# A change to a kernel

A Trainium2 kernel in Tile. Each change is traced through the code before it is run; then its result is given, and at the end why.

## The inputs

From the reference program:

~~~python
D_MODEL = 1024
BATCH = 1
SEQ = 1024
DEPTH = 2
N_EVEN = (DEPTH + 1) // 2
N_ODD = DEPTH // 2
HGRN_DIM = D_MODEL // 2
HGRN_HEAD_DIM = 128
HGRN_HEADS = HGRN_DIM // HGRN_HEAD_DIM
HGRN_CHUNK = 64
S5_DIM = D_MODEL - HGRN_DIM
S5_GROUP = 16
S5_GROUPS = S5_DIM // S5_GROUP
S5_STATE = 64
S5_DT_MIN = 1e-3
S5_DT_MAX = 1e-1
EVEN_IN = 4 * HGRN_DIM + S5_DIM
MLA_HEADS = 8
MLA_Q_RANK = 384
MLA_KV_RANK = 256
MLA_NOPE = 128
MLA_ROPE = 64
MLA_V = 128
MLA_QK = MLA_NOPE + MLA_ROPE
ODD_IN = MLA_Q_RANK + MLA_KV_RANK + MLA_ROPE
ROPE_THETA = 10000.0
Q_BLOCK = 128
D_FF = 2816
CONV_W = 3
EPS = 1e-6
kernel_name = "hybrid_hgrn2_s5_mla_convffn"
~~~

The reference program's inputs, by name, type and shape:

~~~text
x: float32 [1, 1024, 1024]
positions: int32 [1, 1024]
norm_mix_g: float32 [2, 1024]
norm_ffn_g: float32 [2, 1024]
final_norm_g: float32 [1024]
even_w_in: float32 [1, 1024, 2560]
hgrn_lb_logits: float32 [2, 512]
hgrn_norm_g: float32 [1, 512]
s5_a_re: float32 [1, 32, 64]
s5_a_im: float32 [1, 32, 64]
s5_log_dt: float32 [1, 32]
s5_b_re: float32 [1, 32, 64, 16]
s5_b_im: float32 [1, 32, 64, 16]
s5_c_re: float32 [1, 32, 16, 64]
s5_c_im: float32 [1, 32, 16, 64]
s5_d: float32 [1, 512]
s5_w_glu: float32 [1, 512, 512]
s5_b_glu: float32 [1, 512]
even_w_out: float32 [1, 1024, 1024]
odd_w_in: float32 [1, 1024, 704]
mla_q_norm_g: float32 [1, 384]
mla_w_uq: float32 [1, 384, 1536]
mla_kv_norm_g: float32 [1, 256]
mla_w_ukv: float32 [1, 256, 2048]
odd_w_out: float32 [1, 1024, 1024]
ffn_w_in: float32 [2, 1024, 5632]
ffn_conv_w: float32 [2, 3, 2816]
ffn_conv_b: float32 [2, 2816]
ffn_w_out: float32 [2, 2816, 1024]
~~~

## The kernel

This version passes the check below. Parts that the changes do not touch are left out, as marked.

~~~python
import math
from contextlib import ExitStack, contextmanager
import numpy as np
import concourse.bacc as bacc
import concourse.bass as bass
import concourse.tile as tile
from concourse import mybir
from concourse.bass_utils import run_bass_kernel_spmd
from concourse.masks import make_identity
F32 = mybir.dt.float32
F32R = mybir.dt.float32r
BF16 = mybir.dt.bfloat16
# ... lines 13 to 16 left out
P = 128
D = 1024
S = 1024
HALF = 512
KD = D // P
TB = HALF // P
FF = 2816
NF = FF // P
EPS = 1e-6
HG = 512
HEADS = 4
S5C = 8
NCH = S // S5C
GROUPS, STATE, GH = 32, 64, 16
GB = 4
# ... lines 32 to 37 stand in the diff
ROUND = 12582912.0
class Trunk:
    def __init__(self, ctx, tc, a, out):
        self.ctx, self.tc, self.nc, self.a, self.out = ctx, tc, tc.nc, a, out
        pool = lambda **k: ctx.enter_context(tc.tile_pool(reuse_waits="tile", **k))
# ... lines 43 to 64 stand in the diff
        make_identity(nc, self.ident)
        self.ident16 = c.tile([P, P], BF16, name="ident16")
        nc.vector.tensor_copy(self.ident16, self.ident)
        mask = c.tile([P, P], F32, name="mask")
        nc.gpsimd.memset(mask, 0.0)
# ... lines 70 to 74 left out
    def split(self, hi, lo, src, scale=None):
        nc = self.nc
        if scale is None:
            nc.scalar.activation(hi, src, AF.Copy)
            nc.vector.tensor_tensor(out=lo, in0=src, in1=hi.bitcast(F32), op=ALU.subtract)
        else:
            if isinstance(scale, float):
                nc.scalar.activation(hi, src, AF.Copy, scale=scale)
            else:
                nc.scalar.activation(hi, src, AF.Identity, scale=scale)
            nc.vector.scalar_tensor_tensor(
                out=lo, in0=src, scalar=scale, in1=hi.bitcast(F32), op0=ALU.mult, op1=ALU.subtract
            )
    def weight(self, src):
        nc = self.nc
        if len(src.shape) == 4:
            _, k, h, c = src.shape
            n = h * c
            view = lambda t: t[:, : k * n].rearrange("p (k h c) -> p k h c", k=k, h=h)
# ... lines 94 to 102 stand in the diff
        else:
            nc.sync.dma_start(out=view(raw), in_=src)
        self.split(hi[:, : k * n], lo[:, : k * n], raw[:, : k * n])
        v = lambda t: t[:, : k * n].rearrange("p (k n) -> p k n", k=k)
        return v(hi), v(lo)
    def mm3(self, out, l, r, start, stop):
        mm = self.nc.tensor.matmul
        mm(out, l[0], r[0], start=start, stop=False)
        mm(out, l[0], r[1], start=False, stop=False)
        mm(out, l[1], r[0], start=False, stop=stop)
    def rstd(self, ss, n, width, tag="v"):
        nc, sm = self.nc, self.small
        v = sm.tile([P, 16], F32, tag=tag, name="v")[:, :width]
        i = sm.tile([P, 16], I32, tag=tag + "i", name="vi")[:, :width]
        y = sm.tile([P, 16], F32, tag=tag + "y", name="vy")[:, :width]
        t = sm.tile([P, 16], F32, tag=tag + "t", name="vt")[:, :width]
        nc.vector.tensor_scalar(out=v, in0=ss, scalar1=1.0 / n, scalar2=EPS, op0=ALU.mult, op1=ALU.add)
        nc.vector.tensor_scalar(
            out=i, in0=v.bitcast(I32), scalar1=1, scalar2=None, op0=ALU.logical_shift_right
        )
        nc.vector.tensor_scalar(
            out=y.bitcast(I32), in0=i, scalar1=-1, scalar2=0x5F375A86, op0=ALU.mult, op1=ALU.add
        )
        for _ in range(3):
            nc.vector.tensor_tensor(out=t, in0=y, in1=y, op=ALU.mult)
            nc.vector.scalar_tensor_tensor(out=t, in0=t, scalar=-0.5, in1=v, op0=ALU.mult, op1=ALU.mult)
# ... lines 129 to 135 stand in the diff
        nc = self.nc
        hi = self.slot(tags[0], [P, KD, HALF], F32R, name="hn_hi")
        lo = self.slot(tags[1], [P, KD, HALF], F32R, name="hn_lo")
        ss = self.small.tile([P, TB], F32, tag="ss", name="ss")
        for b0 in range(0, TB, batch):
            xs = []
            for t in range(b0, b0 + batch):
                junk = self.small.tile([P, D], F32, tag="xn", name="junk")
                nc.scalar.activation(junk, h[:, t], AF.Square, accum_out=ss[:, t:t + 1])
            r = self.rstd(ss[:, b0:b0 + batch], D, batch)
            for t in range(b0, b0 + batch):
                xn = self.small.tile([P, D], F32, tag="xn", name="xn")
# ... lines 148 to 150 left out
                for q in range(2):
                    ps = self.bank(name="tps", tag="t")
                    for k in range(4):
                        nc.tensor.transpose(
                            ps[:, k * P:(k + 1) * P], xn[:, (4 * q + k) * P:(4 * q + k + 1) * P], self.ident
                        )
                    dst = lambda x: x[:, 4 * q:4 * q + 4, t * P:(t + 1) * P]
# ... lines 158 to 160 left out
        V = self.nc.vector
# ... lines 162 to 165 left out
        V.tensor_scalar(out=r, in0=x, scalar1=-88.0, scalar2=88.7, op0=ALU.max, op1=ALU.min)
        V.tensor_scalar(out=k, in0=r, scalar1=1.0 / math.log(2.0), scalar2=ROUND, op0=ALU.mult, op1=ALU.add)
        V.tensor_scalar(out=k, in0=k, scalar1=ROUND, scalar2=None, op0=ALU.subtract)
# ... lines 169 to 171 left out
        V.tensor_scalar(out=dst, in0=r, scalar1=1.0 / 5040.0, scalar2=None, op0=ALU.mult)
        for c in (1 / 720.0, 1 / 120.0, 1 / 24.0, 1 / 6.0, 0.5, 1.0):
            V.scalar_tensor_tensor(out=dst, in0=dst, scalar=c, in1=r, op0=ALU.add, op1=ALU.mult)
        V.tensor_scalar(out=k, in0=k, scalar1=127.0, scalar2=8388608.0, op0=ALU.add, op1=ALU.mult)
        V.tensor_copy(i, k)
        V.scalar_tensor_tensor(out=dst, in0=dst, scalar=1.0, in1=i.bitcast(F32), op0=ALU.add, op1=ALU.mult)
    def cmul(self, outr, outi, ar, ai, br, bi, t):
        V = self.nc.vector
        V.tensor_tensor(out=outr, in0=ar, in1=br, op=ALU.mult)
        V.tensor_tensor(out=t, in0=ai, in1=bi, op=ALU.mult)
        V.tensor_tensor(out=outr, in0=outr, in1=t, op=ALU.subtract)
        V.tensor_tensor(out=outi, in0=ar, in1=bi, op=ALU.mult)
        V.tensor_tensor(out=t, in0=ai, in1=br, op=ALU.mult)
        V.tensor_tensor(out=outi, in0=outi, in1=t, op=ALU.add)
    def turn_rows(self, src, rows, cols, name):
        ps = self.bank(name=name, tag="t")
        self.nc.tensor.transpose(ps[:cols, :rows], src, self.ident[:rows, :rows])
        return ps[:cols, :rows]
    def s5_setup(self, sp, setup_pool):
        nc, a = self.nc, self.a
        V = nc.vector
        G, H = GROUPS, GH
        st = {}
# ... lines 195 to 203 left out
        st.update(turn=turn, quarter=quarter)
        with setup_pool() as tp:
            tmp = lambda shape, name: tp.tile(shape, F32, name=name, bufs=1)
            cols = {}
            for name in ("a_re", "a_im"):
                rows = tmp([G, P], name + "_rows")
# ... lines 210 to 216 left out
            dt, mag, ang, n, sin, cos, t = (tmp([P, G], x) for x in ("dt", "mag", "ang5", "n5", "sin5", "cos5", "t5"))
# ... lines 218 to 238 left out
            for k in (1, 2, 4):
                lo, hi = slice(1, k + 1), slice(k + 1, 2 * k + 1)
# ... lines 241 to 266 left out
            wide = [P, G, H]
# ... lines 268 to 276 left out
            for dst, order, sc in ((z1, ("c_re", "c_im"), neg), (z2, ("c_im", "c_re"), -1.0)):
                rows = tp.tile([P, 4, P], F32, tag="crows", name="crows", bufs=1)
# ... lines 279 to 300 left out
    def s5_block(self, sp, st, b, u_dram, z_dram, zT):
        nc = self.nc
        V = nc.vector
        gs = slice(GB * b, GB * (b + 1))
        L = S5C
# ... lines 306 to 308 left out
        m, half = b // 2, b % 2
# ... lines 310 to 316 left out
        def power(n, z1, z2, p1, p2, name):
            wide = [P, GB, n, GH]
# ... lines 319 to 328 left out
        ps = self.bank(name="abps", tag="s5")
# ... lines 330 to 350 left out
        V.tensor_tensor(out=ks[:, :, :GH], in0=ks[:, :, :GH], in1=dd, op=ALU.add)
# ... lines 352 to 362 left out
        V.tensor_scalar(out=n, in0=f, scalar1=ROUND, scalar2=ROUND, op0=ALU.add, op1=ALU.subtract)
        V.tensor_tensor(out=f, in0=f, in1=n, op=ALU.subtract)
        sinE = t_(shape3, "sinE")
        nc.scalar.activation(sinE, f, AF.Sin, scale=st["turn"])
# ... lines 367 to 369 left out
        lps = self.bank(name="lsps", tag="s5")
# ... lines 371 to 380 left out
        V.tensor_tensor(out=loc, in0=loc, in1=cosE, op=ALU.mult)
        V.tensor_tensor(out=locs, in0=locs, in1=sinE, op=ALU.mult)
        V.tensor_tensor(out=loc, in0=loc, in1=locs, op=ALU.add)
# ... lines 384 to 390 left out
        V.tensor_tensor(out=w, in0=w, in1=cosE, op=ALU.mult)
        V.tensor_tensor(out=ws, in0=ws, in1=sinE, op=ALU.mult)
        s = t_(shape3, "s")
        V.memset(s[:, :, 0], 0.0)
        V.tensor_tensor(out=s[:, :, 1:], in0=w[:, :, :NCH - 1], in1=ws[:, :, :NCH - 1], op=ALU.subtract)
# ... lines 396 to 402 left out
        V.tensor_scalar(out=q, in0=q, scalar1=0.044715, scalar2=1.0, op0=ALU.mult, op1=ALU.add)
        V.tensor_tensor(out=q, in0=q, in1=y, op=ALU.mult)
        nc.scalar.activation(q, q, AF.Tanh, scale=math.sqrt(2 / math.pi))
        V.scalar_tensor_tensor(out=z, in0=q, scalar=1.0, in1=y, op0=ALU.add, op1=ALU.mult)
# ... lines 407 to 415 left out
        V = nc.vector
        t_ = lambda name: hp.tile([P, HALF], F32, tag="hm", name=name, bufs=6)
        f = t_("f")
        nc.scalar.activation(f, fps, AF.Tanh, scale=0.5)
# ... lines 420 to 422 left out
        V.tensor_scalar(out=kd, in0=f, scalar1=-1.0, scalar2=1.0, op0=ALU.mult, op1=ALU.add)
        V.tensor_copy(d1[:, ::64], f[:, ::64])
        V.memset(f[:, ::64], 0.0)
        V.tensor_tensor_scan(out=e1, data0=f, data1=d1, initial=0.0, op0=ALU.mult, op1=ALU.add)
# ... lines 427 to 429 left out
        V.tensor_tensor(out=kd, in0=kd, in1=inv, op=ALU.mult)
    def hgrn_head(self, hp, hd, kd, qd, el, v, state, first):
        nc = self.nc
        V = nc.vector
# ... lines 434 to 440 left out
        V.tensor_tensor(out=fk[:, 0::2], in0=el[:, 0::2], in1=el[:, 1::2], op=ALU.mult)
# ... lines 442 to 444 left out
        wide = [P, 8, 64]
        V.tensor_tensor(out=c8(qp), in0=c8(qd), in1=fq.unsqueeze(2).to_broadcast(wide), op=ALU.mult)
        V.tensor_tensor(out=c8(k2), in0=c8(kd), in1=fk.unsqueeze(2).to_broadcast(wide), op=ALU.mult)
        aps, tps = self.bank(name="attps", tag="t"), self.bank(name="k2ps", tag="t")
        mm = nc.tensor.matmul
# ... lines 450 to 455 left out
        att, kn = t_("att"), t_("kn2")
# ... lines 457 to 465 left out
        st = t_("st")
        ops = self.bank(name="ohps", tag="t")
# ... lines 468 to 483 left out
        V = nc.vector
        ss = hp.tile([P, TB * HEADS], F32, tag="hss", name="hss")
# ... lines 486 to 491 left out
        V.tensor_tensor(out=v, in0=v, in1=g, op=ALU.mult)
        vv = v.rearrange("p n (h d) -> p (n h) d", d=P)
        V.tensor_tensor(out=vv, in0=vv, in1=r.unsqueeze(2).to_broadcast([P, TB * HEADS, P]), op=ALU.mult)
        for hd in range(HEADS):
# ... lines 496 to 515 left out
        acc = [self.bank(name="tt") for _ in range(TB)]
        for k0 in range(0, KD, 2):
# ... lines 518 to 527 left out
    def even(self, x, hp, s5_pool, y_pool):
        nc, tc, a = self.nc, self.tc, self.a
        V = nc.vector
        w = a["even_w_in"][0]
        g_row = self.gain(a["norm_mix_g"][0:1])
        with tc.high_priority():
            hn = [self.norm_rows(x[0], g_row, batch=1)]
# ... lines 535 to 538 left out
        for m0 in range(0, 4, 2):
            for half in range(2):
                cs = slice(half * 64, half * 64 + 64)
# ... lines 542 to 552 left out
        V.tensor_tensor(out=mx[:, 0], in0=lg[:, 0], in1=lg[:, 1], op=ALU.max)
        V.tensor_tensor(out=lg, in0=lg, in1=mx.to_broadcast([P, 2, HEADS]), op=ALU.subtract)
        self.exp(e, lg, hp, "le")
        V.tensor_tensor(out=lbA, in0=e[:, 0], in1=e[:, 1], op=ALU.add)
        V.reciprocal(lbA, lbA)
        V.tensor_tensor(out=lbB, in0=e[:, 0], in1=lbA, op=ALU.mult)
        V.tensor_scalar(out=lbA, in0=lbB, scalar1=-0.5, scalar2=0.5, op0=ALU.mult, op1=ALU.add)
        V.tensor_tensor(out=lbB, in0=lbB, in1=lbA, op=ALU.add)
# ... lines 561 to 564 left out
        with s5_pool("s5") as tables:
            st = self.s5_setup(tables, lambda: s5_pool("s5_setup"))
            with s5_pool("s5_work") as sp:
# ... lines 568 to 574 left out
                def project(half, step):
# ... lines 576 to 583 left out
                    for h0 in range(0, HEADS, 2):
                        def gates(m, ps):
                            hd = h0 + m
                            el[half, hd] = hp.tile([P, 8], F32, tag="el", name="el", bufs=8)
# ... lines 588 to 613 left out
        with y_pool() as yp:
# ... lines 615 to 622 left out
            for half in range(2):
                hb = self.load_rows(half)
                tiles = [(y[half][:, 0, k], y[half][:, 1, k]) for y in (yb, ya) for k in range(4)]
                rows = a["even_w_out"][0]
# ... lines 627 to 629 left out
    def glu(self, yp, zT):
# ... lines 631 to 634 left out
        for half in range(2):
# ... lines 636 to 642 left out
            for m0 in range(0, 4, 2):
                wt = self.weight(a["s5_w_glu"][0][:, m0 * P:(m0 + 2) * P].rearrange("(k p) n -> p k n", p=P))
# ... lines 645 to 656 left out
    def ffn(self, L, h, pool, after=None):
        nc, tc = self.nc, self.tc
        w_in, w_out = self.a["ffn_w_in"][L], self.a["ffn_w_out"][L]
        taps = self.columns(pool, [self.a["ffn_conv_w"][L][i] for i in range(3)] + [self.a["ffn_conv_b"][L]], NF)
        g_row = self.gain(self.a["norm_ffn_g"][L:L + 1])
        carry = pool.tile([P, NF, 2], F32, name="carry", bufs=1)
        for half in range(2):
            with tc.high_priority():
                hn = self.norm_rows(h[half], g_row)
            for f0, f1 in ((0, 12), (12, NF)):
                g = []
                for f in range(f0, f1, 2):
# ... lines 669 to 671 left out
                    for base in (0, FF):
                        c0 = base + f * P
                        pair = [self.bank(name="au") for _ in range(2)]
                        for kc in range(2):
                            wt = self.weight(
# ... lines 677 to 690 left out
                    for m in range(2):
# ... lines 692 to 694 left out
                        self.split(gt[:, i, 0], gt[:, i, 1], gf)
                        g.append((gt[:, i, 0], gt[:, i, 1]))
                last = after is not None and f1 == NF
                self.project_rows(h[half], g, w_out[f0 * P:f1 * P], after=after if last else None, half=half)
    def conv_gate(self, pool, a, taps, carry, f, half):
# ... lines 700 to 705 left out
        nc.scalar.activation(ax[:, 2:], a, AF.Copy)
# ... lines 707 to 709 left out
        col = lambda i: taps[:, i, f:f + 1]
        nc.vector.tensor_scalar(out=t, in0=ax[:, 2:], scalar1=col(2), scalar2=col(3), op0=ALU.mult, op1=ALU.add)
        for s in (1, 0):
            nc.vector.scalar_tensor_tensor(
                out=t, in0=ax[:, s:s + HALF], scalar=col(s), in1=t, op0=ALU.mult, op1=ALU.add
# ... lines 715 to 726 stand in the diff
                r0 = k0 if not isinstance(w, list) else k0 % 4
                wt = self.weight(rows[r0 * P:(r0 + n) * P, cols].rearrange("(k p) n -> p k n", p=P))
                for t in range(TB):
                    for k in range(n):
                        kk = k0 + k
                        self.mm3(
                            acc[t],
                            [v[:, t * P:(t + 1) * P] for v in x[kk]],
                            [v[:, k] for v in wt],
                            kk == 0, kk == nk - 1,
                        )
            for t in range(TB):
                nc.vector.tensor_tensor(out=h[:, t, cols], in0=h[:, t, cols], in1=acc[t], op=ALU.add)
                if after is not None and col == 1:
                    after(h, half, t)
    def columns(self, pool, rows, n, name="cols"):
        nc = self.nc
        r = len(rows) * n
        assert r <= P
        t = self.small.tile([P, P], F32, tag="rows", name="rows")
        for i, row in enumerate(rows):
            nc.sync.dma_start(out=t[i * n:(i + 1) * n], in_=row.rearrange("(n p) -> n p", p=P))
        ps = self.bank(name="colps", tag="t")
        nc.tensor.transpose(ps[:, :r], t[:r], self.ident[:r, :r])
        c = pool.tile([P, len(rows), n], F32, name=name, bufs=1)
        nc.vector.tensor_copy(c, ps[:, :r].rearrange("p (i n) -> p i n", n=n))
        return c
    def rope_tables(self, pool):
# ... lines 755 to 763 left out
        ps = self.bank(name="posps")
# ... lines 765 to 767 left out
        wide = [P, nb, nf]
        ang, n = (pool.tile(wide, F32, name=x, bufs=1) for x in ("ang", "turns"))
        sin, cos = (pool.tile(wide, F32, name=x, bufs=1) for x in ("sin", "cos"))
        nc.vector.tensor_tensor(
            out=ang, in0=fr.unsqueeze(1).to_broadcast(wide), in1=pos.unsqueeze(2).to_broadcast(wide), op=ALU.mult
        )
        self.reduce(ang, n)
        self.trig(sin, cos, ang, n)
        return cos, sin
    def reduce(self, ang, n):
        V = self.nc.vector
        V.tensor_scalar(out=n, in0=ang, scalar1=1.0 / (2 * math.pi), scalar2=ROUND, op0=ALU.mult, op1=ALU.add)
        V.tensor_scalar(out=n, in0=n, scalar1=ROUND, scalar2=None, op0=ALU.subtract)
        for c in (TWO_PI_HI, TWO_PI_MID, TWO_PI_LO):
            V.scalar_tensor_tensor(out=ang, in0=n, scalar=-c, in1=ang, op0=ALU.mult, op1=ALU.add)
        lim = 3.1415925
        V.tensor_scalar(out=ang, in0=ang, scalar1=lim, scalar2=-lim, op0=ALU.min, op1=ALU.max)
    def trig(self, sin, cos, ang, n):
        nc = self.nc
        V = nc.vector
        nc.scalar.activation(sin, ang, AF.Sin)
        V.scalar_tensor_tensor(out=n, in0=ang, scalar=-1.0, in1=ang, op0=ALU.mult, op1=ALU.max)
# ... lines 790 to 816 stand in the diff
                    tags = ("hn", "hn") if half == 0 else ("h", "g")
                    hn.append(self.norm_rows(h[half], g_row, tags=tags))
                    nc.sync.dma_start(out=spill[half], in_=h[half])
# ... lines 820 to 882 stand in the diff
                    ps.rearrange("p (h c) -> p h c", h=MH),
# ... lines 884 to 895 stand in the diff
                        for k in range(2):
                            tt = t0 + t
                            self.mm3(
                                ps[:, t * 256:(t + 1) * 256],
                                [ck[:, i, k, tt * P:(tt + 1) * P] for i in range(2)],
# ... lines 901 to 941 stand in the diff
            ps = self.bank(name="knps")
            for k in range(2):
# ... lines 944 to 966 stand in the diff
                n = min(HALF, -(-kmax // 256) * 256 - c * HALF)
# ... lines 968 to 978 stand in the diff
                sc.append((ps, min(kmax, (c + 1) * HALF) - c * HALF))
            mx = sm.tile([P, 3], F32, tag="mx", name="mx", bufs=4)
            sv = sm.tile([P, 4], F32, tag="sv", name="sv", bufs=4)
            for c, (ps, n) in enumerate(sc):
                nc.vector.tensor_reduce(out=mx[:, c:c + 1], in_=ps[:, :n], axis=AX.X, op=ALU.max, negate=nch == 1)
# ... lines 984 to 989 left out
            for c, (ps, n) in enumerate(sc):
                nc.scalar.activation(
                    p[:, c * HALF:c * HALF + n], ps[:, :n], AF.Exp, bias=nm, accum_out=sv[:, c:c + 1]
                )
            tot = sv[:, 0:1]
            if nch == 2:
                tot = sv[:, 2:3]
                nc.vector.tensor_tensor(out=tot, in0=sv[:, 0:1], in1=sv[:, 1:2], op=ALU.add)
            nc.vector.reciprocal(out=sv[:, 3:4], in_=tot)
            nc.vector.tensor_scalar(
# ... lines 1000 to 1012 stand in the diff
                    if q is None:
                        off = P
                        nc.gpsimd.memset(hi[:, :P].bitcast(F32), 0.0)
                        nc.gpsimd.memset(lo[:, :P].bitcast(F32), 0.0)
                        continue
                    w = 256 * u + P * v
                    nc.tensor.transpose(ps[:, w:w + P], pb[q][:, kk * P:(kk + 1) * P], self.ident)
            self.split(hi[:, off:], lo[:, off:], ps[:, off:])
            for u, (kk, _) in enumerate(order[j:j + 2]):
                self.mm3(
                    ops[:, :256],
                    [vt[:, x, kk, e * VD:(e + 1) * VD] for x in range(2)],
                    [x[:, 256 * u:256 * u + 256] for x in (hi, lo)],
# ... lines 1026 to 1031 stand in the diff
    def final(self, g_row, pool):
        nc = self.nc
        def after(h, half, t):
            ss = pool.tile([P, 1], F32, tag="fss", name="fss")
            o = pool.tile([P, D], F32, tag="fo", name="o")
            nc.scalar.activation(o, h[:, t], AF.Square, accum_out=ss)
            r = self.rstd(ss, D, 1, "f")
            nc.vector.scalar_tensor_tensor(
                out=o, in0=h[:, t], scalar=r, in1=g_row, op0=ALU.mult, op1=ALU.mult
            )
            t0 = half * HALF + t * P
            nc.sync.dma_start(out=self.out[t0:t0 + P], in_=o)
        return after
    def load_rows(self, half):
        h = self.slot("h", [P, TB, D], name="h")
        for t in range(TB):
            t0 = half * HALF + t * P
            self.nc.sync.dma_start(out=h[:, t], in_=self.a["x"][0, t0:t0 + P])
        return h
def trunk(tc, a, out, parts=("mix0", "ffn0", "mix1", "ffn1")):
    with ExitStack() as ctx:
        T = Trunk(ctx, tc, a, out)
        pool = lambda n: tc.tile_pool(name=n, bufs=2, reuse_waits="tile")
# ... lines 1055 to 1068 stand in the diff
                        tc.nc.sync.dma_start(
                            out=fin, in_=a["final_norm_g"].rearrange("(o d) -> o d", o=1).to_broadcast([P, D])
                        )
                        last = T.final(fin, fp)
                    T.ffn(L, h, fp, after=last)
INS = [
    "x", "positions", "norm_mix_g", "norm_ffn_g", "final_norm_g", "even_w_in", "hgrn_lb_logits",
    "hgrn_norm_g", "s5_a_re", "s5_a_im", "s5_log_dt", "s5_b_re", "s5_b_im", "s5_c_re", "s5_c_im",
    "s5_d", "s5_w_glu", "s5_b_glu", "even_w_out", "odd_w_in", "mla_q_norm_g", "mla_w_uq",
    "mla_kv_norm_g", "mla_w_ukv", "odd_w_out", "ffn_w_in", "ffn_conv_w", "ffn_conv_b", "ffn_w_out",
]
def build(shapes, **kw):
    nc = bacc.Bacc("TRN2", target_bir_lowering=False, num_devices=1, dynamic_dma_scratch_size=1024)
    a = {
        n: nc.dram_tensor(f"in_{n}", list(shapes[n]), I32 if n == "positions" else F32, kind="ExternalInput").ap()
        for n in INS
    }
    out = nc.dram_tensor("trunk_out", [S, D], F32, kind="ExternalOutput").ap()
# ... lines 1087 to 1094 left out
~~~

## The check

Each version is built for the chip and then run in the instruction-level simulator with its race detector on. The run must end, and the outputs must be finite and agree with the reference within bounds. A version can fail by a data race, a semaphore race, a deadlock, NaN or inf, wrong values, a read of memory that it has not written, or a refusal by the build. The simulator fills memory that was never written with NaN and refuses most reads of bytes that still belong to an earlier tile. Tile gives a tile its slot at its first write; tiles of one tag take their slots in the order in which the code first writes them, while other ready work may be reordered; a deadlock over slots is found when the kernel is built.

## Change 1, to the kernel above

~~~diff
--- before.py
+++ after.py
@@ -32,6 +32,8 @@
 QR, KVR, ROPE, NOPE, VD, MH = 384, 256, 64, 128, 128, 8
 QK = NOPE + ROPE
 ORDER = (0, 1, 2, 3)
+AHEAD = 2
+ROPE_LAG = 8
 TWO_PI_HI = 6.28125
 TWO_PI_MID = float(np.float32(2 * math.pi - TWO_PI_HI))
 TWO_PI_LO = float(np.float32(2 * math.pi - TWO_PI_HI - TWO_PI_MID))
@@ -43,22 +45,27 @@
         self.const = pool(name="const", bufs=1)
         self.big = pool(name="big", bufs=7)
         self.small = pool(name="small", bufs=2)
+        self.ps = pool(name="ps", bufs=1, space=bass.MemoryType.PSUM)
         self.constants()
     @contextmanager
-    def weights(self, bufs):
+    def weights(self, bufs, size=1024):
         with self.tc.tile_pool(name="w", bufs=2, reuse_waits="tile") as self.w:
-            self.wb = bufs
+            self.wb, self.wsize = bufs, size
             yield
-    @contextmanager
     def psum(self, **banks):
-        with self.tc.tile_pool(name="ps", bufs=1, space=bass.MemoryType.PSUM, reuse_waits="tile") as self.ps:
-            self.banks = banks
-            yield
+        self.rings, b = {}, 0
+        for tag, n in banks.items():
+            self.rings[tag] = [list(range(b, b + n)), 0]
+            b += n
+        assert b <= 8
     def slot(self, tag, shape, dtype=F32, name="slot"):
         bufs = {"h": 2, "hn": 2, "g": 3}[tag]
         return self.big.tile(shape, dtype, tag=tag, name=name, bufs=bufs)
     def bank(self, name="bank", tag="mm"):
-        return self.ps.tile([P, HALF], F32, tag=tag, name=name, bufs=self.banks[tag])
+        ring = self.rings[tag]
+        b = ring[0][ring[1] % len(ring[0])]
+        ring[1] += 1
+        return self.ps.tile([P, HALF], F32, tag=f"b{b}", name=name, bufs=1)
     def constants(self):
         nc, c = self.nc, self.const
         self.ident = c.tile([P, P], F32, name="ident")
@@ -94,9 +101,9 @@
         else:
             _, k, n = src.shape
             view = lambda t: t[:, : k * n].rearrange("p (k n) -> p k n", k=k)
-        raw = self.w.tile([P, 1024], F32, tag="raw", name="raw", bufs=2 if self.wb < 5 else 3)
-        hi = self.w.tile([P, 1024], F32R, tag="whi", name="whi", bufs=self.wb)
-        lo = self.w.tile([P, 1024], F32R, tag="wlo", name="wlo", bufs=self.wb)
+        raw = self.w.tile([P, self.wsize], F32, tag="raw", name="raw", bufs=2 if self.wb < 5 else 3)
+        hi = self.w.tile([P, self.wsize], F32R, tag="whi", name="whi", bufs=self.wb)
+        lo = self.w.tile([P, self.wsize], F32R, tag="wlo", name="wlo", bufs=self.wb)
         if len(src.shape) == 4:
             for i in range(k):
                 nc.sync.dma_start(out=view(raw)[:, i], in_=src[:, i])
@@ -129,7 +136,7 @@
             nc.vector.scalar_tensor_tensor(out=y, in0=t, scalar=1.5, in1=y, op0=ALU.add, op1=ALU.mult)
         return y
     def gain(self, row):
-        t = self.w.tile([P, D], F32, tag="gain", name="gain", bufs=1)
+        t = self.const.tile([P, D], F32, tag="gain", name="gain", bufs=1)
         self.nc.sync.dma_start(out=t, in_=row.to_broadcast([P, D]))
         return t
     def norm_rows(self, h, g, batch=4, tags=("hn", "hn")):
@@ -715,12 +722,12 @@
             )
         nc.scalar.activation(t, t, AF.Silu)
         return t
-    def project_rows(self, h, x, w, after=None, half=0):
+    def project_rows(self, h, x, w, after=None, half=0, tags=("mm",) * TB):
         nc = self.nc
         nk = len(x)
         for col in range(2):
             cols = slice(col * HALF, (col + 1) * HALF)
-            acc = [self.bank(name="row") for _ in range(TB)]
+            acc = [self.bank(name="row", tag=tag) for tag in tags]
             for k0 in range(0, nk, 2):
                 n = min(2, nk - k0)
                 rows = w if not isinstance(w, list) else w[k0 // 4]
@@ -790,27 +797,32 @@
         V.tensor_scalar(out=ang, in0=n, scalar1=-1.0, scalar2=math.pi / 2, op0=ALU.mult, op1=ALU.add)
         nc.scalar.activation(cos, ang, AF.Sin)
     def rotate(self, pool, dst, src, cos, sin):
-        V = self.nc.vector
-        n = dst.shape[1]
-        x, y = src[:, :, : ROPE // 2], src[:, :, ROPE // 2:]
-        t = pool.tile([P, 8, ROPE // 2], F32, tag="rot", name="rot")[:, :n]
-        for o, u, v, op in ((dst[:, :, : ROPE // 2], cos, sin, ALU.subtract), (dst[:, :, ROPE // 2:], sin, cos, ALU.add)):
-            V.tensor_tensor(out=o, in0=x, in1=u, op=ALU.mult)
-            V.tensor_tensor(out=t, in0=y, in1=v, op=ALU.mult)
-            V.tensor_tensor(out=o, in0=o, in1=t, op=op)
+        nc = self.nc
+        n, f = dst.shape[1], ROPE // 2
+        two = lambda x: x.rearrange("p a (z f) -> p a z f", z=2)
+        wide = [P, n, 2, f]
+        pc, ps = (pool.tile([P, MH, 2, f], F32, tag="rot" + x, name="rot")[:, :n] for x in "cs")
+        nc.vector.tensor_tensor(out=pc, in0=two(src), in1=cos.unsqueeze(2).to_broadcast(wide), op=ALU.mult)
+        nc.vector.tensor_tensor(out=ps, in0=two(src), in1=sin.unsqueeze(2).to_broadcast(wide), op=ALU.mult)
+        d = two(dst)
+        nc.gpsimd.tensor_tensor(out=d[:, :, 0], in0=pc[:, :, 0], in1=ps[:, :, 1], op=ALU.subtract)
+        nc.vector.tensor_tensor(out=d[:, :, 1], in0=pc[:, :, 1], in1=ps[:, :, 0], op=ALU.add)
     def mla(self, h, keep, pool):
         nc, tc, a = self.nc, self.tc, self.a
         NT = S // P
         w_in = a["odd_w_in"][0]
         w_uq, w_ukv = a["mla_w_uq"][0], a["mla_w_ukv"][0]
-        g_row = self.gain(a["norm_mix_g"][1:2])
         spill = [tc.dram_tile([P, TB, D], F32, name=f"h_spill{i}") for i in range(2)]
-        with self.psum(mm=6, t=2), pool("mla_in") as tp:
-            qg = self.columns(tp, [a["mla_q_norm_g"][0]], QR // P, "qg")
-            kg = self.columns(tp, [a["mla_kv_norm_g"][0]], KVR // P, "kg")
+        ka = keep.tile([P, S], F32R, name="ka", bufs=1)
+        kb = keep.tile([P, S], F32R, name="kb", bufs=1)
+        with self.weights(8, 768), pool("mla_in") as tp:
+            self.psum(mm=6, t=2)
+            g_row = self.gain(a["norm_mix_g"][1:2])
+            gains = {}
+            for name, n in (("q", QR), ("kv", KVR)):
+                gains[name] = tp.tile([P, n], F32, name=name + "_gain", bufs=1)
+                nc.sync.dma_start(out=gains[name], in_=a[f"mla_{name}_norm_g"].to_broadcast([P, n]))
             cos, sin = self.rope_tables(tp)
-            ka = keep.tile([P, S], F32R, name="ka", bufs=1)
-            kb = keep.tile([P, S], F32R, name="kb", bufs=1)
             hn = []
             for half in range(2):
                 with tc.high_priority():
@@ -820,63 +832,23 @@
             cq = [self.slot("g", [P, QR // P, S], F32R, name=n) for n in ("cq_hi", "cq_lo")]
             ck = self.slot("h", [P, 2, KVR // P, S], F32R, name="ckv")
             qr = self.slot("h", [P, NT, MH * ROPE], F32, name="qr")
-            for half in range(2):
-                span = slice(half * HALF, (half + 1) * HALF)
-                for c0, n, r, gain in ((0, QR, QR, qg), (QR, KVR + ROPE, KVR, kg)):
-                    acc = [self.bank(name="low") for _ in range(TB)]
-                    for k0 in range(0, KD, 2):
-                        wt = self.weight(w_in[k0 * P:(k0 + 2) * P, c0:c0 + n].rearrange("(k p) n -> p k n", p=P))
-                        for t in range(TB):
-                            for k in range(2):
-                                self.mm3(
-                                    acc[t][:, :n],
-                                    [x[:, k0 + k, t * P:(t + 1) * P] for x in hn[half]],
-                                    [x[:, k] for x in wt],
-                                    k0 + k == 0, k0 + k == KD - 1,
-                                )
-                    ss = tp.tile([P, TB], F32, tag="lss", name="lss")
-                    low = tp.tile([P, TB, QR], F32, tag="low", name="low", bufs=1)
-                    for t in range(TB):
-                        nc.scalar.activation(low[:, t, :r], acc[t][:, :r], AF.Square, accum_out=ss[:, t:t + 1])
-                    rs = self.rstd(ss, r, TB, "l")
-                    if n > r:
-                        kr = tp.tile([P, TB, ROPE], F32, tag="kr", name="kr")
-                    for t in range(TB):
-                        nc.vector.tensor_scalar(
-                            out=low[:, t, :r], in0=acc[t][:, :r], scalar1=rs[:, t:t + 1], scalar2=None, op0=ALU.mult
-                        )
-                        if n > r:
-                            nc.scalar.activation(kr[:, t], acc[t][:, r:n], AF.Copy)
-                    for k in range(r // P):
-                        ps = self.bank(name="lps", tag="t")
-                        for t in range(TB):
-                            nc.tensor.transpose(ps[:, t * P:(t + 1) * P], low[:, t, k * P:(k + 1) * P], self.ident)
-                        if r == QR:
-                            dst = [x[:, k, span] for x in cq]
-                        else:
-                            dst = [ck[:, i, k, span] for i in range(2)]
-                        self.split(dst[0], dst[1], ps, scale=gain[:, 0, k:k + 1])
-                    if n > r:
-                        rr = tp.tile([P, TB, 2 * ROPE], F32, tag="rr", name="rr")
-                        self.rotate(tp, rr[:, :, :ROPE], kr, cos[:, half * TB:(half + 1) * TB], sin[:, half * TB:(half + 1) * TB])
-                        ps = self.bank(name="krps", tag="t")
-                        nc.gpsimd.tensor_copy(rr[:, :, ROPE:], rr[:, :, :ROPE])
-                        for t in range(TB):
-                            nc.tensor.transpose(ps[:, t * P:(t + 1) * P], rr[:, t], self.ident)
-                        for lo, x in ((slice(0, ROPE), ka), (slice(ROPE, P), kb)):
-                            y = kb if x is ka else ka
-                            nc.scalar.activation(y[lo, span], ps[lo], AF.Copy)
-                            nc.vector.tensor_tensor(
-                                out=x[lo, span], in0=ps[lo], in1=y[lo, span].bitcast(F32), op=ALU.subtract
-                            )
+            parts = (("q", 0, QR, QR, cq), ("kv", QR, KVR + ROPE, KVR, [ck[:, 0], ck[:, 1]]))
+            wts = {
+                name: [
+                    self.weight(w_in[k0 * P:(k0 + 2) * P, c0:c0 + n].rearrange("(k p) n -> p k n", p=P))
+                    for k0 in range(0, KD, 2)
+                ]
+                for name, c0, n, _, _ in parts
+            }
             wr = w_uq.rearrange("(k p) (h c) -> p k h c", p=P, c=QK)[:, :, :, NOPE:]
-            wa, wb = self.weight(wr[:, 0:2]), self.weight(wr[:, 2:3])
-            for t in range(NT):
+            wide = [P, MH, ROPE // 2]
+            rope = []
+            def q_rope(t):
+                if not rope:
+                    rope.extend([x[:, 0] for x in self.weight(wr[:, k:k + 1])] for k in range(3))
                 ps = self.bank(name="qrps")
                 for k in range(3):
-                    wk = [x[:, k] for x in wa] if k < 2 else [x[:, 0] for x in wb]
-                    self.mm3(ps, [x[:, k, t * P:(t + 1) * P] for x in cq], wk, k == 0, k == 2)
-                wide = [P, MH, ROPE // 2]
+                    self.mm3(ps, [x[:, k, t * P:(t + 1) * P] for x in cq], rope[k], k == 0, k == 2)
                 self.rotate(
                     tp,
                     qr[:, t].rearrange("p (h c) -> p h c", h=MH),
@@ -884,12 +856,66 @@
                     cos[:, t].unsqueeze(1).to_broadcast(wide),
                     sin[:, t].unsqueeze(1).to_broadcast(wide),
                 )
-        with self.psum(mm=2, sc=3, t=2, o=1), pool("attn") as at:
+            for t in range(NT):
+                half, tb = t // TB, t % TB
+                cols = slice(t * P, (t + 1) * P)
+                if tb == 0:
+                    kr = tp.tile([P, TB, ROPE], F32, tag="kr", name="kr")
+                ss = tp.tile([P, 2], F32, tag="lss", name="lss")
+                acc = []
+                for j, (name, c0, n, r, dst) in enumerate(parts):
+                    ps = self.bank(name="low")
+                    for k in range(KD):
+                        self.mm3(
+                            ps[:, :n],
+                            [x[:, k, tb * P:(tb + 1) * P] for x in hn[half]],
+                            [x[:, k % 2] for x in wts[name][k // 2]],
+                            k == 0, k == KD - 1,
+                        )
+                    low = tp.tile([P, QR], F32, tag="low", name="low", bufs=4)
+                    nc.scalar.activation(low[:, :r], ps[:, :r], AF.Square, scale=r ** -0.5, accum_out=ss[:, j:j + 1])
+                    acc.append((ps, low))
+                nc.scalar.activation(kr[:, tb], acc[1][0][:, KVR:KVR + ROPE], AF.Copy)
+                rs = self.rstd(ss, 1, 2, "l")
+                for j, (name, c0, n, r, dst) in enumerate(parts):
+                    ps, low = acc[j]
+                    nc.vector.scalar_tensor_tensor(
+                        out=low[:, :r], in0=ps[:, :r], scalar=rs[:, j:j + 1], in1=gains[name], op0=ALU.mult, op1=ALU.mult
+                    )
+                    ps = self.bank(name="lps", tag="t")
+                    for k in range(r // P):
+                        nc.tensor.transpose(ps[:, k * P:(k + 1) * P], low[:, k * P:(k + 1) * P], self.ident)
+                    self.split(dst[0][:, :, cols], dst[1][:, :, cols], ps[:, :r].rearrange("p (k n) -> p k n", n=P))
+                if tb == TB - 1:
+                    span = slice(half * HALF, (half + 1) * HALF)
+                    rr = tp.tile([P, TB, 2 * ROPE], F32, tag="rr", name="rr")
+                    self.rotate(tp, rr[:, :, :ROPE], kr, cos[:, half * TB:(half + 1) * TB], sin[:, half * TB:(half + 1) * TB])
+                    ps = self.bank(name="krps", tag="t")
+                    nc.gpsimd.tensor_copy(rr[:, :, ROPE:], rr[:, :, :ROPE])
+                    for u in range(TB):
+                        nc.tensor.transpose(ps[:, u * P:(u + 1) * P], rr[:, u], self.ident)
+                    for lo, x in ((slice(0, ROPE), ka), (slice(ROPE, P), kb)):
+                        y = kb if x is ka else ka
+                        nc.scalar.activation(y[lo, span], ps[lo], AF.Copy)
+                        nc.vector.tensor_tensor(
+                            out=x[lo, span], in0=ps[lo], in1=y[lo, span].bitcast(F32), op=ALU.subtract
+                        )
+                if t >= ROPE_LAG:
+                    q_rope(t - ROPE_LAG)
+            for t in range(NT - ROPE_LAG, NT):
+                q_rope(t)
+        with self.weights(3), pool("attn") as at:
+            self.psum(mm=2, sc=3, o=1, t=2)
             o = [tc.dram_tile([P, MH, HALF], F32, name=f"o_spill{i}") for i in range(2)]
-            for hp in range(MH // 2):
-                wkv = self.weight(w_ukv[:, hp * 512:(hp + 1) * 512].rearrange("(k p) n -> p k n", p=P))
-                vt = self.slot("g", [P, 2, NT, 2 * VD], F32R, name="vt")
-                wv = [x.rearrange("p k (e n) -> p k e n", e=2)[:, :, :, NOPE:] for x in wkv]
+            wkv, heads, vt, scored, last = {}, {}, {}, [], {}
+            def prepare(hd):
+                hp, e = hd // 2, hd % 2
+                if e == 0:
+                    wkv[hp] = self.weight(w_ukv[:, hp * 512:(hp + 1) * 512].rearrange("(k p) n -> p k n", p=P))
+                heads[hd] = self.head(at, hd, e, wkv[hp], w_uq, cq, ck, qr)
+            def values(hp):
+                vt[hp] = self.slot("g", [P, 2, NT, 2 * VD], F32R, name="vt")
+                wv = [x.rearrange("p k (e n) -> p k e n", e=2)[:, :, :, NOPE:] for x in wkv[hp]]
                 for t0 in range(0, NT, 2):
                     ps = self.bank(name="vps")
                     for t in range(2):
@@ -901,41 +927,48 @@
                                 [x[:, k] for x in wv],
                                 k == 0, k == 1,
                             )
-                    self.split(vt[:, 0, t0:t0 + 2], vt[:, 1, t0:t0 + 2], ps.rearrange("p (t n) -> p t n", t=2))
-                qb = [self.slot("hn", [P, 3, S], F32R, name="qb") for _ in range(2)]
-                for half in range(2):
-                    span = slice(half * HALF, (half + 1) * HALF)
-                    ps = self.bank(name="qsps", tag="t")
-                    for t in range(TB):
-                        nc.tensor.transpose(
-                            ps[:, t * P:(t + 1) * P], qr[:, half * TB + t, hp * P:(hp + 1) * P], self.ident
-                        )
-                    for e in range(2):
-                        hi, lo = slice(e * ROPE, (e + 1) * ROPE), slice((1 - e) * ROPE, (2 - e) * ROPE)
-                        st = qb[e][:, 2, span]
-                        self.split(st[hi], st[lo], ps[hi], scale=QK ** -0.5)
-                for e in range(2):
-                    self.head(at, 2 * hp + e, e, wkv, w_uq, cq, ck, qb[e], (ka, kb)[e], (kb, ka)[e], vt, o)
+                    self.split(vt[hp][:, 0, t0:t0 + 2], vt[hp][:, 1, t0:t0 + 2], ps.rearrange("p (t n) -> p t n", t=2))
+            def weigh():
+                hd, i, pb = scored.pop(0)
+                if hd // 2 not in vt:
+                    values(hd // 2)
+                self.mix(at, hd, hd % 2, i, pb, vt[hd // 2], o[i // 2], last.get(i // 2) if hd == MH - 1 else None)
+            for hd in range(MH):
+                prepare(hd)
+                for i in ORDER:
+                    scored.append((hd, i, self.scores(at, hd % 2, i, heads[hd], (ka, kb)[hd % 2], (kb, ka)[hd % 2])))
+                    if len(scored) > AHEAD:
+                        weigh()
+                    if hd == MH - 1 and i == ORDER[0]:
+                        last[0] = self.gather(o[0], MH - 1)
+            while scored:
+                weigh()
             h2 = []
-        with self.psum(mm=6, t=2):
             for half in range(2):
                 hb = self.slot("h", [P, TB, D], name="h")
                 nc.sync.dma_start(out=hb, in_=spill[half])
                 h2.append(hb)
-                hi = self.slot("g", [P, MH, HALF], F32R, name="o_hi")
-                lo = self.slot("g", [P, MH, HALF], F32R, name="o_lo")
-                ob = self.slot("hn", [P, MH, HALF], F32, name="o_rows")
-                nc.sync.dma_start(out=ob, in_=o[half])
-                for k in range(MH):
-                    self.split(hi[:, k], lo[:, k], ob[:, k])
-                self.project_rows(hb, [(hi[:, k], lo[:, k]) for k in range(MH)], a["odd_w_out"][0])
+                hi, lo = last[0] if half == 0 else self.gather(o[1], MH)
+                self.project_rows(
+                    hb, [(hi[:, k], lo[:, k]) for k in range(MH)], a["odd_w_out"][0], tags=("mm", "mm", "sc", "sc")
+                )
         return h2
-    def head(self, at, hd, e, wkv, w_uq, cq, ck, qb, ka, kb, vt, o):
+    def gather(self, o, n):
+        hi = self.slot("g", [P, MH, HALF], F32R, name="o_hi")
+        lo = self.slot("g", [P, MH, HALF], F32R, name="o_lo")
+        rows = self.slot("hn", [P, MH, HALF], F32, name="o_rows")
+        self.nc.sync.dma_start(out=rows[:, :n], in_=o[:, :n])
+        for k in range(n):
+            self.split(hi[:, k], lo[:, k], rows[:, k])
+        return hi, lo
+    def head(self, at, hd, e, wkv, w_uq, cq, ck, qr):
         nc = self.nc
         scale = QK ** -0.5
         wq = self.weight(w_uq[:, hd * QK:hd * QK + NOPE].rearrange("(k p) n -> p k n", p=P))
-        NT = S // P
-        kn, qn, qs = [], [], []
+        qb = self.slot("hn", [P, 3, S], F32R, name="qb")
+        kn = []
+        pair = slice((hd - e) * ROPE, (hd - e + 2) * ROPE)
+        hi, lo = slice(e * ROPE, (e + 1) * ROPE), slice((1 - e) * ROPE, (2 - e) * ROPE)
         for half in range(2):
             span = slice(half * HALF, (half + 1) * HALF)
             kt = at.tile([P, 2, HALF], F32R, tag="kn", name="kn", bufs=4)
@@ -944,23 +977,26 @@
                 self.mm3(ps, [x[:, k, e * 256:e * 256 + NOPE] for x in wkv], [ck[:, i, k, span] for i in range(2)], k == 0, k == 1)
             self.split(kt[:, 0], kt[:, 1], ps)
             kn.append(kt)
-            qt = qb[:, 0:2, span]
             ps = self.bank(name="qnps")
             for k in range(3):
                 self.mm3(ps, [x[:, k] for x in wq], [x[:, k, span] for x in cq], k == 0, k == 2)
-            self.split(qt[:, 0], qt[:, 1], ps, scale=scale)
-            qn.append(qt)
-            qs.append(qb[:, 2, span])
-        for i in ORDER:
-            self.attend(at, hd, e, i, qn[i // 2], qs[i // 2], kn, ka, kb, vt, o[i // 2])
-    def attend(self, at, hd, e, i, qt, st, kn, ka, kb, vt, o):
+            self.split(qb[:, 0, span], qb[:, 1, span], ps, scale=scale)
+            ps = self.bank(name="qsps", tag="t")
+            for t in range(TB):
+                nc.tensor.transpose(ps[:, t * P:(t + 1) * P], qr[:, half * TB + t, pair], self.ident)
+            st = qb[:, 2, span]
+            self.split(st[hi], st[lo], ps[hi], scale=scale)
+        return kn, qb
+    def scores(self, at, e, i, head, ka, kb):
         nc = self.nc
         sm = self.small
+        kn, qb = head
+        hr = slice(e * ROPE, (e + 1) * ROPE)
         pb = []
         for b in (2 * i, 2 * i + 1):
-            rows = slice((b % TB) * P, (b % TB + 1) * P)
+            rows = slice(b * P, (b + 1) * P)
             kmax = (b + 1) * P
-            p = at.tile([P, S], F32, tag="p", name="p", bufs=4)
+            p = at.tile([P, S], F32, tag="p", name="p", bufs=6)
             nch = -(-kmax // HALF)
             sc = []
             for c in range(nch):
@@ -968,11 +1004,10 @@
                 cols = slice(c * HALF, c * HALF + n)
                 ps = self.bank(name="score", tag="sc")
                 mm = nc.tensor.matmul
-                self.mm3(ps[:, :n], [qt[:, j, rows] for j in range(2)], [kn[c][:, j, :n] for j in range(2)], True, False)
+                self.mm3(ps[:, :n], [qb[:, j, rows] for j in range(2)], [kn[c][:, j, :n] for j in range(2)], True, False)
                 diag = kmax > c * HALF and kmax <= (c + 1) * HALF
-                mm(ps[:, :n], st[:, rows], ka[:, cols], start=False, stop=False)
-                hr = slice(e * ROPE, (e + 1) * ROPE)
-                mm(ps[:, :n], st[hr, rows], kb[hr, cols], start=False, stop=not diag)
+                mm(ps[:, :n], qb[:, 2, rows], ka[:, cols], start=False, stop=False)
+                mm(ps[:, :n], qb[hr, 2, rows], kb[hr, cols], start=False, stop=not diag)
                 if diag:
                     d0 = b * P - c * HALF
                     mm(ps[:, d0:d0 + P], self.ident16, self.mask16, start=False, stop=True)
@@ -1000,13 +1035,16 @@
                 out=p[:, :kmax], in0=p[:, :kmax], scalar1=sv[:, 3:4], scalar2=None, op0=ALU.mult
             )
             pb.append(p)
+        return pb
+    def mix(self, at, hd, e, i, pb, vt, o, direct=None):
+        nc = self.nc
         ops = self.bank(name="ops", tag="o")
         kA, kB = 2 * i, 2 * i + 1
         order = [(kB, (None, 1)), (kA, (0, 1))] + [(kk, (0, 1)) for kk in range(kA)]
         for j in range(0, len(order), 2):
             ps = self.bank(name="ptps", tag="t")
-            hi = at.tile([P, HALF], F32R, tag="pth", name="pth", bufs=4)
-            lo = at.tile([P, HALF], F32R, tag="ptl", name="ptl", bufs=4)
+            hi = at.tile([P, HALF], F32R, tag="pth", name="pth", bufs=3)
+            lo = at.tile([P, HALF], F32R, tag="ptl", name="ptl", bufs=3)
             off = 0
             for u, (kk, src) in enumerate(order[j:j + 2]):
                 for v, q in enumerate(src):
@@ -1026,6 +1064,9 @@
                     j + u == 0, j + u == len(order) - 1,
                 )
         c0 = (kA % TB) * P
+        if direct is not None:
+            self.split(direct[0][:, hd, c0:c0 + 256], direct[1][:, hd, c0:c0 + 256], ops[:, :256])
+            return
         ot = at.tile([P, 256], F32, tag="ot", name="ot")
         nc.scalar.activation(ot, ops[:, :256], AF.Copy)
         nc.sync.dma_start(out=o[:, hd, c0:c0 + 256], in_=ot)
@@ -1055,14 +1096,16 @@
         h = [T.load_rows(i) for i in range(2)]
         for part in parts:
             if part == "mix0":
-                with T.weights(3), T.psum(mm=4, t=2, s5=2), pool("hgrn") as hp:
+                T.psum(mm=4, s5=2, t=2)
+                with T.weights(3), pool("hgrn") as hp:
                     h = T.even(h, hp, pool, lambda: pool("mix_out"))
             elif part == "mix1":
-                with T.weights(3), pool("mla") as keep:
+                with pool("mla") as keep:
                     h = T.mla(h, keep, pool)
             else:
                 L = int(part[3])
-                with T.weights(5), T.psum(mm=6, t=2), pool(part) as fp:
+                T.psum(mm=6, t=2)
+                with T.weights(5), pool(part) as fp:
                     last = None
                     if part == parts[-1]:
                         fin = fp.tile([P, D], F32, name="final_g", bufs=1)
~~~

### Trace

1. The diff in order.
- Constants `AHEAD = 2` and `ROPE_LAG = 8` are added.
- The PSUM pool now lives for the whole kernel, with tags `b0` to `b7` at `bufs=1`. `psum` only builds rings, and `bank` deals them round robin.
- `weights` gains a size. `gain` moves to `const`. `project_rows` takes bank tags.
- `rotate` becomes two wide products, one GpSimd subtract and one VectorE add.
- The low-rank phase holds 8 weights and walks `t` over 8 blocks.
- Attention splits into `prepare`, `scores`, `values`, `mix` and `gather`. `p` goes from 4 to 6 buffers, and `pth`/`ptl` from 4 to 3.
- `mix0` and the ffn parts call `T.psum` as a plain statement.

2. Rings. The removed `@contextmanager` stood over `psum`; the one over `weights` stays. Every part calls `psum` before its first `bank`, and `constants()` as printed takes none. All calls sum to 8: 4+2+2, 6+2, 2+3+1+2. It is enough that a dealt bank is free by program order. In ffn the live set is two pairs, then four accumulators, from a ring of six. In `scores` for i=3, block 6 takes b2, b3 and block 7 takes b4, b2. The Exp of block 6 on b2 is issued earlier, so b2 frees. The offsets drift with later calls, but at most two of three are live. `hgrn_head` takes `aps`, `tps`, then `ops` from a ring of two. The lines between, and those after `ops`, are left out, so a stricter ring there cannot be judged.

3. `rotate`. With pc=[x·cos, y·cos] and ps=[x·sin, y·sin], the lines give `pc[0]-ps[1]` = x·cos−y·sin and `pc[1]+ps[0]` = y·cos+x·sin, the old formulas. Does GpSimd touch PSUM? The PSUM source is read only by the two `nc.vector` products; `pc`, `ps` and `dst` are SBUF tiles, so the Trainium skill's PSUM page, which bars GpSimd, is respected. Each VectorE product has one PSUM input at most. Shapes are [P,n,2,32] on all operands of the two products, with n 4 or 8.

4. Low-rank weights. `weights(8, 768)`: q is 2·384=768 elements, kv 2·320=640, rope 1·8·64=512. All fit. Eight are held. The ninth, in `q_rope(0)`, needs the first slot, last read at t=7. `if t >= ROPE_LAG` is never true for t in 0..7, so `q_rope` runs only after the loop. Three more weights reuse q slots whose reads are all earlier.

5. Does `qr` deadlock on tag `h`? The order is hn1_hi (in h[0]'s slot, after spill 0), `ckv` (in h[1]'s slot, after spill 1), then `qr` in hn1_hi's slot. hn1_hi is last read by the matmuls of t=7, before `q_rope(0)` in the code. Tag `g`: hn1_lo, cq_hi, cq_lo, three of three.

6. Norm arithmetic. `scale=r ** -0.5` under Square makes `ss` the mean square, and `rstd(ss, 1, 2, "l")` adds EPS. t=0 fills columns 0 and 1 before `rstd` reads both. `low` is the Square's junk output, then fully rewritten over `:r`. The gain is now along the row and is applied before the transpose, with `gains[name]` as [P,384] and [P,256]. The transposes fill 384 or 256 columns, and `split` writes `dst[0][:, :, cols]` of [P,3,128] or [P,2,128]. Over t=0 to 7, all of S is covered. `kr` gets columns 256:320 of the kv bank, within n=320, and is complete at tb=3.

7. Attention weights, three buffers. prepare(0): wkv0, wq0. prepare(1): wq1. prepare(2): wkv1 over wq0. When is `values(0)`? Appending (0,2) makes three entries, so (0,0) pops there, before prepare(1). `values(1)` runs at (2,2), after wkv1 and before prepare(3). So `wkv[hp]` is live each time.

8. `p`: at most three entries are pending, two tiles each, six of six; `weigh` pops before the next `scores`. `kn`: two per head, four slots. `qb`: two `hn` slots; qb2 reuses qb0, whose scores all precede prepare(2). `rows = slice(b * P, ...)` matches full-S `qb`; `pair` is columns 128·hp to 128·hp+128.

9. `vt` and `gather`. vt1 is written at (2,2), after the mixes of (1,2) and (1,3) at (2,0) and (2,1); its single `g` slot is free. At (7,0) the list is (6,2),(6,3),(7,0); (6,2) pops, then `gather(o[0], 7)` reads heads 0..6. (6,0) and (6,1) were mixed at (6,2) and (6,3), so all fourteen writes precede the read. `o_hi`/`o_lo` need the cq slots, last read in prepare(7); `rows` needs qb6's slot, last read by scores(6,3).

10. Who writes `o_hi[:, 7]`? (7,0) pops at (7,2) with `last.get(0)` set, writing columns 0:256; (7,1) pops at (7,3), writing 256:512. i=2,3 get None and go to `o[1]`, gathered in full after the drain. The second gather takes vt3's slot and one of the first pair's, free once the half-0 projection has read them. `hb` takes the slots of `ckv` and `qr`, both finished. `project_rows` uses b0, b1 and two of the three sc banks, distinct within a column.

11. Space, attention phase, bytes per partition.
- big: 7·16384=114688.
- const: 1536+4096=5632.
- small as printed: 64+3·512+8192+1024+256=11072.
- keep: 8192. w: 8·4096=32768.
- attn: 16384+24576+12288+2048=55296.

The sum is 227648. The SBUF page gives 224 KiB active (229376); if the 1024-byte DMA scratch replaces the usual carveout, 228352 remain, about 700 over. The old phase sums the same way to 223552; the change adds 8192 for `p` and drops 4096. The low-rank phase: w 58368, mla_in about 27400 plus unseen rope scratch, giving about 225400. Both are close, and unseen small or const tiles could tip them.

12. Correction to step 2: `s5` and `t` swap places only in bank numbers, with counts unchanged, so that hunk adds nothing.

13. Weighing. No printed access is unordered, unwritten or wrong. The riskiest new access is the direct write of head 7 into a partly gathered `o_hi`, closed by `gather` running at `i == ORDER[0]` before (7,0) is popped and by `rows[:, :n]` with n=7. Remaining doubts are SBUF space, with a few hundred bytes left in the estimate, and a slot deadlock from round-robin `t` banks in the omitted HGRN lines. The forecast is a pass.

Verdict before the run: it passes the check (chance of passing: 77 in 100).

### Result

The version passed the check.

## Why change 1 passed

A near version deadlocked:

~~~text
DeadlockException: Deadlock detected!
Tile whi_9473 (needed by I-9476, InstActivation from kernel.py::80) is waiting for a slot of tag 'whi' (without tag= or offset=, a tile's tag is its name) of pool 'w' (bufs=8); all of that tag's slots are held by whi_9169, whi_9175, whi_9181, whi_9187, whi_9193, whi_9199, whi_9205, whi_9211.
If the tiles on a line above must be live at the same time, raise bufs= for their tag or give some of them another tag.
  line 1124, in kernel: nc = build({n: v.shape for n, v in arrays.items()})
  line 1119, in build: with tile.TileContext(nc, schedule_with_timeline_sim=True) as tc:
~~~

From that version to this one (the hunks that bear on the fault; 8 others are left out):

~~~diff
--- before.py
+++ after.py
@@ -34,5 +34,5 @@
 ORDER = (0, 1, 2, 3)
 AHEAD = 2
-ROPE_LAG = 2
+ROPE_LAG = 8
 TWO_PI_HI = 6.28125
 TWO_PI_MID = float(np.float32(2 * math.pi - TWO_PI_HI))
~~~

The easiest place to break was the point where `q_rope` runs. `weights(8, 768)` gives `whi` eight slots, and `wts` fills them with four q and four kv weights. Every block of the `t` loop reads all eight, so none frees before the matmuls of `t`=7.

`q_rope` asks for three more on its first call. With `ROPE_LAG = 8`, `if t >= ROPE_LAG` is false for `t` 0 to 7, and `for t in range(NT - ROPE_LAG, NT)` calls it only after all eight blocks. The ninth weight then waits only on reads the code has already issued.

The near version has `ROPE_LAG = 2`, so `q_rope(0)` comes at `t`=2. The message shows `whi_9473` waiting, "needed by I-9476, InstActivation", the first line of `split`, with eight tiles holding all of `bufs=8`. Those tiles still need readers at `t`=3 to 7. How the cycle closes is not shown, since the near version's `bank` is not printed: with one `mm` tag, as before the change, the `qrps` bank, which needs the rope weight, would have to be first written before later `low` banks. In the `bank` of the passing version this path is absent at a lag of 2: from the first `q_rope` on, each step draws three banks from a ring of six, so `qrps` and later `low` tiles share no tag. The message names only the `whi` wait; the first-write order per tag is the checker's rule.

A second wait, not run alone, lies there too: `qr` shares the two `h` slots with `ckv` and the half-1 `hn_hi`, and `hn_hi` is read until `t`=7. The same value covers it.

On a chip. No chip run of this version is shown, and a pass in the simulator leaves that open.

The trace in hindsight. The forecast was right. Step 4 decided it: eight held weights and `q_rope` only after the loop. Step 5 closed the matching wait of `qr`.

Step 2 is false in "block 6 takes b2, b3 and block 7 takes b4, b2" and in "The offsets drift with later calls". A head draws 4 + 8 = 12 banks from a ring of three, so each head starts at b2; i=3 starts after eight draws, and block 6 takes b4, b2, block 7 takes b3, b4.

The result settles step 11's space doubt and step 2's doubt over the HGRN banks, at least for the build and simulator. Step 11 guessed at unseen small and const tiles; step 2 rested on left-out HGRN lines.

To carry over. When a change keeps a whole set of weights resident and lags a consumer that draws from the same tag, find the last read of each held slot and check that the lag puts the extra request after it in code order. Do the same for any output tile that reuses a slot read in that loop.
